# A change to a kernel

A Trainium2 kernel in raw Bass. Each change is traced through the code before it is run; then its result is given, and at the end why.

## The inputs

From the reference program:

~~~python
D_MODEL = 4096
BATCH = 1
SEQ = 256
DEPTH = 1
DEC_BATCH = 1
DEC_SEQ = 32
PAST_LEN = 128
CHUNK = 64
N_META = 16
EPS = 1e-6
V_HEAD = 128
QK_NOPE = 128
QK_ROPE = 64
Q_LORA = 1536
KV_LORA = 512
MLA_HEADS = (D_MODEL // 2) // V_HEAD
MLA_WIDTH = MLA_HEADS * V_HEAD
ATTN_SCALE = (QK_NOPE + QK_ROPE) ** -0.5
ROPE_THETA = 10000.0
Q_BLOCK = 128
ML_DV = 512
ML_DQK = 256
ML_HEADS = (D_MODEL // 2) // ML_DV
ML_WIDTH = ML_HEADS * ML_DV
ML_BLOCK = 16
D_MIX = MLA_WIDTH + ML_WIDTH
OFF_CQ = 0
OFF_CKV = OFF_CQ + Q_LORA
OFF_KPE = OFF_CKV + KV_LORA
OFF_MQ = OFF_KPE + QK_ROPE
OFF_MK = OFF_MQ + ML_HEADS * ML_DQK
OFF_MV = OFF_MK + ML_HEADS * ML_DQK
OFF_MO = OFF_MV + ML_WIDTH
OFF_MI = OFF_MO + ML_WIDTH
OFF_MF = OFF_MI + ML_HEADS
OFF_ZA = OFF_MF + ML_HEADS
OFF_ZB = OFF_ZA + MLA_WIDTH
IN_COLS = OFF_ZB + ML_WIDTH
kernel_name = 'hymba_mla_mlstm_streaming_step'
_drawn_inputs = setup_inputs
def setup_inputs(seed: int = 0) -> dict:
    key = jax.random.key(seed)
    ks = jax.random.split(key, 24)
    nrm = lambda k, shape, s=1.0: s * jax.random.normal(k, shape, jnp.float32)
    gain = lambda k, shape: 1.0 + 0.02 * jax.random.normal(k, shape, jnp.float32)
    return {
        'x_prompt': nrm(ks[0], (BATCH, SEQ, D_MODEL)),
        'x_sample': nrm(ks[1], (DEC_BATCH, DEC_SEQ, D_MODEL)),
        'cache_ckv': nrm(ks[2], (DEC_BATCH, PAST_LEN, KV_LORA)),
        'cache_kpe': nrm(ks[3], (DEC_BATCH, PAST_LEN, QK_ROPE)),
        'state_C': nrm(ks[4], (DEC_BATCH, ML_HEADS, ML_DQK, ML_DV), 0.1),
        'state_n': nrm(ks[5], (DEC_BATCH, ML_HEADS, ML_DQK), 0.5),
        'state_m': nrm(ks[6], (DEC_BATCH, ML_HEADS)),
        'meta_tokens': nrm(ks[7], (N_META, D_MODEL)),
        'norm_gain': gain(ks[8], (D_MODEL,)),
        'w_in': nrm(ks[9], (D_MODEL, IN_COLS), D_MODEL ** -0.5),
        'b_igate': nrm(ks[10], (ML_HEADS,), 0.1),
        'b_fgate': 3.0 + nrm(ks[11], (ML_HEADS,), 0.1),
        'q_a_norm': gain(ks[12], (Q_LORA,)),
        'w_q_up': nrm(ks[13], (Q_LORA, MLA_HEADS * (QK_NOPE + QK_ROPE)), Q_LORA ** -0.5),
        'q_nope_norm': gain(ks[14], (QK_NOPE,)),
        'q_rope_norm': gain(ks[15], (QK_ROPE,)),
        'kv_a_norm': gain(ks[16], (KV_LORA,)),
        'k_rope_norm': gain(ks[17], (QK_ROPE,)),
        'w_kv_up': nrm(ks[18], (KV_LORA, MLA_HEADS * (QK_NOPE + V_HEAD)), KV_LORA ** -0.5),
        'k_nope_norm': gain(ks[19], (QK_NOPE,)),
        'ml_out_norm': gain(ks[20], (ML_HEADS, ML_DV)),
        'w_out': nrm(ks[21], (D_MIX, D_MODEL), D_MIX ** -0.5),
    }
def setup_inputs(seed=0):
    import zlib
    import numpy as np
    out = dict(_drawn_inputs(seed))
    spreads = {}
    factors = {'q_a_norm': 8.0,
     'q_nope_norm': 8.0,
     'q_rope_norm': 8.0,
     'kv_a_norm': 2.787,
     'k_rope_norm': 2.83,
     'k_nope_norm': 8.0,
     'ml_out_norm': 8.0}
    for name, (base, spread) in spreads.items():
        noise = np.random.default_rng([zlib.crc32(name.encode()), seed]).standard_normal(out[name].shape)
        drawn = base * np.exp(spread * noise) if base else spread * noise
        out[name] = __import__('jax').numpy.asarray(drawn.astype(out[name].dtype))
    for name, factor in factors.items():
        out[name] = (out[name] * factor).astype(out[name].dtype)
    return out
~~~

## The kernel

This version passes the check below. Parts that the changes do not touch are left out, as marked.

~~~python
from contextlib import ExitStack
import concourse.bass as bass
import numpy as np
from concourse import mybir
D_MODEL = 4096
SEQ, DEC, PAST, N_META = 256, 32, 128, 16
KV_LORA, Q_LORA, ROPE = 512, 1536, 64
MLA_HEADS, NOPE, V_HEAD = 16, 128, 128
ML_HEADS, DQK, DV = 4, 256, 512
OFF_CQ = 0
OFF_CKV = OFF_CQ + Q_LORA
OFF_KPE = OFF_CKV + KV_LORA
# ... lines 13 to 23 left out
P = 128
NT = N_META + SEQ + DEC
NQ = SEQ + DEC
NKV = NT + PAST
C_SAMPLE = N_META + SEQ
KT = D_MODEL // P
KQ = Q_LORA // P
KC = KV_LORA // P
TOK = [(0, 128), (128, 128), (256, 48)]
TAIL = C_SAMPLE - 256
X_TOK = [(0, 112), (112, 96), (208, 96)]
WIDE = 72
NKX = NKV + N_META
PROB = [(0, N_META + P), (256, C_SAMPLE), (560, NKX - 256)]
PROB_COLS = 864
QT = [(0, 128), (128, 128), (256, 32)]
MQT = [(0, 112), (112, 128), (240, 48)]
X_ROW = 320
CK_ROW = 448
ROW_GAP = 32
SQUARE = 32
Y_BLOCKS = NQ // SQUARE
Y_LAST = 4
LATENT_GAP = 16
MLW = [(0, 288), (288, 176), (464, 48)]
LAST = NT - 64
ML_KEYS = [np.arange(0, P), np.arange(P, 2 * P), np.tile(np.arange(LAST, NT), 2)]
SCRATCH = 1024
ML_ZERO = 4
# ... lines 53 to 99 left out
def use(phase, bank, nth=0, i=0):
    before, uses = BASE[phase]
    return before[bank] + nth + i * uses[bank]
# ... lines 103 to 112 left out
CONST_COLS = _n
CONST_FIRST = 128 + 112 + G_ROWS
def shape_constants(inputs):
# ... lines 116 to 139 left out
    for (c0, _), s, (at, width) in zip(TOK, ML_KEYS, MLW):
# ... lines 141 to 143 left out
    barred = np.zeros((3, NQ + NKX), np.float32)
    for r, (q0, q1, k0) in enumerate(((0, CHUNK, N_META + CHUNK), (P, P + CHUNK, N_META + P + CHUNK), (SEQ, NQ, 256))):
# ... lines 146 to 150 left out
    for at, name in ((G_X, "norm_gain"), (G_QA, "q_a_norm"), (G_KVA, "kv_a_norm"), (G_MLO, "ml_out_norm"),
                     (G_QN, "q_nope_norm"), (G_KN, "k_nope_norm"), (G_N0, "state_n")):
        rows = np.asarray(inputs[name]).reshape(-1, P)
        t[:, at:at + len(rows)] = rows.T
    for at, name in ((G_QR, "q_rope_norm"), (G_KR, "k_rope_norm")):
# ... lines 156 to 158 left out
def hymba_step(nc, x_prompt, x_sample, cache_ckv, cache_kpe, state_C, state_n, state_m, meta, norm_gain,
# ... lines 160 to 166 left out
    with ctx:
        def keep(stack):
            return lambda name, shape, dt=f32: stack.enter_context(nc.sbuf_tensor(name, shape, dt))
        def sem(name):
            return ctx.enter_context(nc.semaphore(name))
# ... lines 172 to 175 left out
        con = sb("con", [P, CONST_COLS])
# ... lines 177 to 183 left out
        keep(pt)("attnT_", [P, MLA_HEADS - 2, NQ])
        ksh0 = keep(pt)("ksh0", [P, 2 * NQ], f32r)
# ... lines 186 to 190 left out
        def c(name, rows=P):
            a, w = CONST_AT[name]
            return con[0:rows, a:a + w]
        ident, blockones, rot, dup = c("ident"), c("blockones"), c("rot"), c("dup", 72)
        cosT, sinT, G = c("cos"), c("sin"), c("gains")
        px = ExitStack()
        keep(px)("row_gap", [P, ROW_GAP])
        xhi_ = keep(px)("xhi", [P, KT, X_ROW], f32r)
        xlo_ = keep(px)("xlo", [P, KT, X_ROW], f32r)
        xhi, xlo = xhi_[:, :, 0:NT], xlo_[:, :, 0:NT]
        mhi, mlo = xhi_[:, :, N_META:NT], xlo_[:, :, N_META:NT]
        mask = con[:, CONST_AT["cos"][0]:CONST_AT["cos"][0] + 512]
        p1 = ExitStack()
        xt = keep(p1)("xt", [P, 3, D_MODEL])
        p1.close()
        p2 = ExitStack()
        sb2 = keep(p2)
        sb2("latent_gap", [P, LATENT_GAP])
        cqhi = sb2("cqhi", [P, KQ, X_ROW], f32r)[:, :, 0:NQ]
# ... lines 210 to 220 stand in the diff
        sqb = keep(ps)("sqb", [P, 3 * NQ])
        rsb = keep(ps)("rsb", [P, 3 * NQ])
        ps.close()
        sqr = sb2("sqr", [P, 3 * NQ], f32r)
        rsr = sb2("rsr", [P, 3 * NQ], f32r)
        rope1 = sb2("rope1", [P, NT])
        rope2 = sb2("rope2", [P, NT])
        qrot = sb2("qrot", [P, NQ])
        nmax = sb2("nmax", [P, 3])
        psum_ = sb2("psumrow", [P, 3])
        pinv = sb2("pinv", [P, 3])
        gsc = sb2("gsc", [P, 3])
        pa = ExitStack()
        prob = keep(pa)("prob", [P, PROB_COLS])
        probT = keep(pa)("probT", [P, 608])
        pa.close()
        pb = ExitStack()
        keep(pb)("prob_", [P, PROB_COLS])
# ... lines 239 to 245 stand in the diff
        qsh, qsl = rsr[:, :].rearrange("p (t n) -> p t n", t=3), cqsl
        ksh = (ksh0[:, 0:NKV], ksh1[:, :])
# ... lines 248 to 250 left out
        rs3 = rsb[:, :].rearrange("p (t n) -> p t n", t=3)
        rs2 = rsb[:, :].rearrange("p (t n) -> p t n", t=2)
        kpr = kn[:, 0, 0:NT]
        kpe_n = kn[:, 1, 0:NT]
# ... lines 255 to 261 left out
        sb3 = keep(p3)
        hT = sb3("hT", [P, 16, NQ])
        kwh = sb3("kwh", [P, 4, DQK], f32r)
        kwl = sb3("kwl", [P, 2, DQK], f32r)
        vth = sb3("vth", [P, 3, DV], f32r)
        vtl = sb3("vtl", [P, 3, DV], f32r)
        E = sb3("E", [P, 464 + WIDE])
        Pth = sb3("Pth", [P, 464 + WIDE], f32r)
        Ptl = sb3("Ptl", [P, 464 + WIDE], f32r)
        Mb = sb3("Mb", [P, NT + 1])
        Mh = sb3("Mh", [P, NT + 1])
        rows = {n: sb3(n, [ML_HEADS, NT + 1]) for n in ("bsum", "Mrow")}
        rows_ = {n: sb3(n, [P, NT + w]) for n, w in (("crow", 64), ("mrow", 1))}
        rows.update({n: rows_[n][0:ML_HEADS, :] for n in rows_})
        ccol = sb3("ccol", [P, 3, ML_HEADS])
        emcol = sb3("emcol", [P, 3, ML_HEADS])
        wi = sb3("wi", [P, DEC])
        nML = sb3("nML", [P, 2])
        wtmp = sb3("wtmp", [P, 4])
        decay = sb3("decay", [P, 1])
        qw = sb3("qw", [P, 2, WIDE])
        C0 = sb3("C0", [P, 2, DV])
        Cout = sb3("Cout", [P, 4, DV])
        nrow = sb3("nrow", [1, 2 * DQK])
        n0row = sb3("n0row", [1, DQK])
        dsb = sb3("dsb", [P, 3])
        dinv = sb3("dinv", [P, 3])
        hss = sb3("hss", [P, 3])
        hfac = sb3("hfac", [P, 3])
        hn = sb3("hn", [P, 3, DV])
        rows.update({n: hn[0:ML_HEADS, t, 0:NT + 1] for t, n in enumerate(("ig", "xf", "lf"))})
        pm = ExitStack()
        mqT = keep(pm)("mqT", [P, 2, NT])
        mkD = keep(pm)("mkT", [P, 2, NT + 64])
# ... lines 296 to 309 left out
        bank = [ctx.enter_context(nc.psum_tensor(f"bank{b}", [P, 512], f32)) for b in range(8)]
        full = [sem(f"bank{b}_full") for b in range(8)]
        free = [sem(f"bank{b}_free") for b in range(8)]
# ... lines 313 to 317 left out
        const_in, ident_in, eps_set = sem("const_in"), sem("ident_and_gains_in"), sem("eps_set")
# ... lines 319 to 328 left out
        kp_st, rope_zero, qn_zero, barred_in, kp_rows, ck_out, ck_tail_out, kp_out = (sem(n) for n in (
            "kpe_stored", "rope_zeroed", "qn_zeroed", "barred_in", "kpe_rows", "ckv_out", "ckv_tail_out", "kpe_out"))
        gsc_d, ones_d = sem("scaled_gains"), sem("ones_rounded")
        cq_sqh, cq_sql, q_sqh, q_sql, k_sqh, k_sql = (sem(n) for n in (
            "cq_square_hi", "cq_square_lo", "q_square_hi", "q_square_lo", "k_square_hi", "k_square_lo"))
        q_sq, q_rs, q_fin = (sem(n) for n in ("q_squares", "q_rstd", "q_normed"))
# ... lines 335 to 340 stand in the diff
        mask_in, gb_in = sem("mask_in"), sem("gate_bias_in")
        r_v, r_abs, r_e, r_l, r_c, r_em = (sem(n) for n in ("row_vec", "row_abs", "row_exp", "row_ln", "ccol_done", "emcol_done"))
# ... lines 343 to 363 left out
        def store_y(eng, g, i, f, w):
            s, cs = slice(SQUARE * i, SQUARE * i + SQUARE), ds(g * 512 + P * i + f, w)
            eng.dma_start(y_p[0, :, cs].rearrange("(j c) f -> c j f", c=SQUARE),
                          ytok[s, 0:SEQ // SQUARE, f:f + w]).then_inc(y_out, 16)
            eng.dma_start(y_s[0, :, cs], ytok[s, SEQ // SQUARE, f:f + w]).then_inc(y_out, 16)
        block = ctx.enter_context(nc.Block())
        @block.sync
        def _(sp):
# ... lines 372 to 406 left out
            def first_tables(n):
                if n == 0:
                    sp.dma_start(con[:, CONST_FIRST:CONST_COLS], consts[:, CONST_FIRST:CONST_COLS]).then_inc(const_in, 16)
# ... lines 410 to 423 left out
                    sp.dma_start(cacher[:, 576:640], cache_kpe[0]).then_inc(cache_in, 16)
            group(KT // 2, OFF_CQ + 512, between=first_tables)
# ... lines 426 to 436 stand in the diff
                dst = raw[:, n % RAW_SLOTS, 0:8 * 72].rearrange("p (k c) -> p k c", k=8)
                load(b, n % RAW_SLOTS, dst[:, :, 0:ROPE], w_in_t[:, 8 * n:8 * n + 8, OFF_KPE:OFF_KPE + ROPE])
                load(b, n % RAW_SLOTS, dst[:, :, ROPE:72], w_in_t[:, 8 * n:8 * n + 8, OFF_MI:OFF_MI + 8])
            def turn_rows(phase, i, n):
# ... lines 441 to 443 left out
                for a in range(0, P, 32):
                    z = a + 32 if a % 64 == 0 else a - 32
                    sp.dma_start(qrot[a:a + 32, :], qp[z:z + 32, :]).then_inc(rot_in, 16)
# ... lines 447 to 457 left out
            def first_rows(m):
                if m == 2:
                    sp.wait_ge(kp_rows, 1)
                    sp.wait_ge(free[7], use("latent", 7, 2) + 1)
# ... lines 462 to 492 left out
            def ml(b0, h):
# ... lines 494 to 500 left out
                def values(n):
# ... lines 502 to 509 left out
                    if n == 12 and h == 0:
                        sp.wait_ge(r_v, 9)
                        sp.dma_start(m_p.rearrange("a h -> h a"), rows["mrow"][:, C_SAMPLE - 1:C_SAMPLE]).then_inc(m_out, 16)
# ... lines 513 to 563 left out
        def landed(before, local, extra=0, dmas=1):
# ... lines 565 to 568 left out
        def ml_keys(row, t):
            at = (0, P, LAST)[t]
# ... lines 571 to 581 left out
        def steps(n, now, after, hooks=lambda k: None):
# ... lines 583 to 594 left out
        def _(act):
# ... lines 596 to 656 left out
            def ckv_hooks(k):
# ... lines 658 to 664 left out
                if k == 16:
                    act.wait_ge(free[4], use("ckv", 4) + 1)
                    nc.scalar.activation(rs3[:, 0, :], rs3[:, 0, :], ACT.Ln).then_inc(cq_rs, 1)
                    act.wait_ge(cq_rs, 1)
                    nc.scalar.activation(rs3[:, 0, :], rs3[:, 0, :], ACT.Exp, scale=-0.5).then_inc(cq_rs, 1)
                if 18 <= k < 18 + KQ:
                    t = k - 18
                    act.wait_ge(cq_n, t + 1)
                    nc.scalar.copy(cqhi[:, t, :], cqraw[:, t, :]).then_inc(cq_hi, 1)
# ... lines 674 to 685 left out
            def latent_norm(k):
                if k == 4:
                    rstd(rs2[:, 0, 0:NT], bank[5][:, 0:NT], 1.0 / KV_LORA, 5, use("latent", 5), ck_rs)
                if k == 6:
                    act.wait_ge(full[4], use("latent", 4) + 1)
                    nc.scalar.copy(ckhi[:, :, NT:NKV], bank[4][:, :].rearrange("p (t n) -> p t n", t=KC))\
                      .then_inc(ck_hi, 1)
                if k == 7:
                    for t in range(KC):
                        act.wait_ge(ck_n, t + 1)
                        nc.scalar.copy(ckhi[:, t, 0:NT], ckvf[:, t, :]).then_inc(ck_hi, 1)
# ... lines 697 to 703 left out
            def q_square_hi(phase, i, n):
                if n == 0:
                    act.wait_ge(ck_n, KC)
# ... lines 707 to 713 left out
            def k_square_hi(phase, i, n, t):
                b = (3, 0)[t]
                act.wait_ge(free[b], use(phase, b, (0, 1)[t], i) + 1)
                nc.scalar.activation(ksh[t], kn[:, t, 0:NKV], ACT.Square).then_inc(k_sqh, 1)
            def pair_end(phase, i, n):
                k_square_hi(phase, i, n, 0)
                act.wait_ge(full[2], use(phase, 2, 1, i) + 1)
                nc.scalar.copy(vt[:, 2:4, :], bank[2][:, :].rearrange("p (a c) -> p a c", a=2)).then_inc(free[2], 1)
                k_square_hi(phase, i, n, 1)
            def latent(k):
                if k == 12:
                    act.wait_ge(free[6], use("latent", 6, 2) + 1)
                    act.dma_start(ckv_p[0, 256:272, :], orow[0:TAIL, 0:512]).then_inc(ck_tail_out, 16)
                    act.dma_start(ckv_s[0, :, :], orow[TAIL:48, 0:512]).then_inc(ck_tail_out, 16)
# ... lines 728 to 733 stand in the diff
                    for t, b in ((0, 4), (1, 5)):
                        act.wait_ge(full[b], use("latent", b, 1) + 1)
                        nc.scalar.copy(orow[:, 512 * t:512 * t + 512], bank[b][:, :]).then_inc(free[b], 1)
                    act.wait_ge(free[4], use("latent", 4, 1) + 1)
                    act.dma_start(ckv_p[0, 0:128, :], orow[:, 0:512]).then_inc(ck_out, 16)
                    act.wait_ge(free[5], use("latent", 5, 1) + 1)
                    act.dma_start(ckv_p[0, 128:256, :], orow[:, 512:1024]).then_inc(ck_out, 16)
            steps(PAIR_UNITS, pair_units(0), pair_units(1), latent)
# ... lines 742 to 744 left out
            def k_rstd(phase, i, j):
                for t in range(2):
# ... lines 747 to 754 stand in the diff
                    act.wait_ge(full[7], use(phase, 7, h, i) + 1)
                for t, (b, c0, n) in enumerate(((4, 0, P), (4, 144, P), (5, 0, DEC))):
                    act.wait_ge(mx, 3 * hh + (2, 2, 3)[t])
                    at, w = PROB[t]
                    nc.scalar.activation(prob[0:n, at:at + w], bank[b][0:n, c0:c0 + w], ACT.Exp,
                                         bias=nmax[0:n, t:t + 1], accum_out=psum_[0:n, t:t + 1])\
                      .then_inc((ex, free[4], free[5])[t], 1)
            def pt_main(phase, i, j, h):
                hh = 2 * j + h
                act.wait_ge(full[6], use(phase, 6, 1 + h, i) + 1)
                nc.scalar.copy(probT[:, 0:320], bank[6][:, 0:320]).then_inc(free[6], 1)
            def attn_evict(phase, i, j, h):
                act.wait_ge(full[5], use(phase, 5, 2 + h, i) + 1)
                nc.scalar.copy(attnT[:, ds(2 * j + h, 1), :], bank[5][:, 0:NQ]).then_inc(free[5], 1)
            def attention(phase, i, j):
# ... lines 770 to 775 stand in the diff
                        pt_main(phase, i, j, 0)
                        exps(phase, i, j, 1)
# ... lines 778 to 796 left out
            def qk_evict(phase, i, h):
                for ct in (0, 2):
                    act.wait_ge(full[ct], use(phase, ct, 0, i) + 1)
                    if ct == 0:
                        nc.scalar.copy(mqT[:, 0, N_META:NT], bank[0][:, N_META:NT]).then_inc(free[0], 1)
                    else:
                        nc.scalar.mul(mkT[:, 0, :], bank[2][:, 0:NT], DQK ** -0.5).then_inc(free[2], 1)
            def mv_evict(phase, nth, i, h):
                for ct in (0, 2):
                    act.wait_ge(full[ct], use(phase, ct, nth, i) + 1)
                    nc.scalar.copy(mvT[:, ct, :], bank[ct][:, 0:NT]).then_inc(free[ct], 1)
# ... lines 808 to 826 left out
            def mlstm(phase, i, h):
                def hooks(k):
                    if k == 3:
                        act.wait_ge(full[4], use(phase, 4, 0, i) + 1)
                        nc.scalar.copy(Mb[:, :], bank[4][:, 0:NT + 1]).then_inc(free[4], 1)
# ... lines 832 to 835 left out
                        nc.scalar.activation(decay[:, :], Mb[:, NT:NT + 1], ACT.Exp,
                                             bias=nML[:, 1:2]).then_inc(dec_d, 1)
# ... lines 838 to 852 left out
                    if k == 8:
                        act.wait_ge(p_d, h + 1)
                        nc.scalar.copy(Pth[:, :], E[:, :]).then_inc(ph_d, 1)
                    if k == 9:
                        for t, b, nth in ((0, 6, 1), (1, 7, 1), (2, 4, 1)):
                            act.wait_ge(full[b], use(phase, b, nth, i) + 1)
                            nc.scalar.copy(vth[:, t, :], bank[b][:, :]).then_inc(vth_d, 1)
# ... lines 860 to 928 left out
        def _(dve):
            tt, ts_, stt = nc.vector.tensor_tensor, nc.vector.tensor_scalar, nc.vector.scalar_tensor_tensor
            nc.vector.memset(epsc[:, :], EPS).then_inc(eps_set, 1)
            dve.wait_ge(ident_in, 16)
            ts_(ones_r[:, :], ident, 0.0, 1.0, ALU.mult, ALU.add).then_inc(ones_d, 1)
# ... lines 934 to 941 left out
            def x_tile(k):
                b = 4 + k % 4
                dve.wait_ge(xhi_d, k + 1)
                stt(xlo[:, k, :], bank[b][:, 0:NT], G[:, G_X + k:G_X + k + 1], xhi[:, k, :].bitcast(f32),
                    ALU.mult, ALU.subtract).then_inc(free[b], 1)
# ... lines 947 to 956 left out
            def row_squares(k):
                if k == 0:
                    dve.wait_ge(xsq, 3 * SQ_PARTS)
                    dve.wait_ge(ident_in, 16)
# ... lines 961 to 967 left out
                if k == 10:
                    dve.wait_ge(full[4], use("rms", 4) + 1)
                    ts_(vB[:, :], bank[4][:, 0:NT], 1.0 / D_MODEL, EPS, ALU.mult, ALU.add).then_inc(free[4], 1)
                    dve.wait_ge(free[4], use("rms", 4) + 1)
                    ts_(eB, vB[:, :], EPS, None, ALU.mult).then_inc(eB_d, 1)
# ... lines 973 to 976 left out
            dve.wait_ge(const_in, 16)
            ts_(gsc[:, 0:1], G[:, G_QN:G_QN + 1], ATTN_SCALE, None, ALU.mult).then_inc(gsc_d, 1)
            ts_(gsc[:, 1:2], G[:, G_QR:G_QR + 1], ATTN_SCALE, None, ALU.mult).then_inc(gsc_d, 1)
            dve.wait_ge(gsc_d, 2)
            ts_(gsc[:, 2:3], G[:, G_QT:G_QT + 1], ATTN_SCALE, None, ALU.mult).then_inc(gsc_d, 1)
            nc.vector.tensor_copy(blockones_r[:, :], blockones).then_inc(ones_d, 1)
            nc.vector.memset(qn_[:, 2 * NQ:SEQ + NQ + WIDE], 0.0).then_inc(qn_zero, 1)
            ts_(rope1[:, 0:P], rot, G[:, G_KR:G_KR + 1], None, ALU.mult).then_inc(gsc_d, 1)
            def cq_square_lo(t):
                dve.wait_ge(cq_sq, t + 1)
                dve.wait_ge(cq_sqh, t + 1)
                tt(cqsl[:, t % 3, :], sq3[:, t % 3, :], cqsh[:, t % 2, :].bitcast(f32), ALU.subtract).then_inc(cq_sql, 1)
            def ckv_hooks(k):
# ... lines 990 to 996 left out
                if 17 <= k < 17 + KQ + 1:
# ... lines 998 to 1003 left out
                    if t > 0:
                        dve.wait_ge(cq_hi, t)
                        tt(cqlo[:, t - 1, :], cqraw[:, t - 1, :], cqhi[:, t - 1, :].bitcast(f32),
                           ALU.subtract).then_inc(cq_lo, 1)
# ... lines 1008 to 1016 left out
            def latent_norm(k):
                if k == 5:
                    dve.wait_ge(ck_rs, 1)
                    for t in range(KC):
                        stt(ckvf[:, t, :], ckvf[:, t, :], G[:, G_KVA + t:G_KVA + t + 1], rs2[:, 0, 0:NT],
                            ALU.mult, ALU.mult).then_inc(ck_n, 1)
                if k == 6:
                    dve.wait_ge(ck_hi, 1)
# ... lines 1025 to 1033 stand in the diff
            def latent(k):
                if k == 0:
                    for t in range(KC):
                        dve.wait_ge(ck_hi, t + 2)
                        tt(cklo[:, t, 0:NT], ckvf[:, t, :], ckhi[:, t, 0:NT].bitcast(f32),
                           ALU.subtract).then_inc(ck_lo, 1)
                if k == 2:
                    dve.wait_ge(full[6], use("latent", 6) + 1)
                    nc.vector.tensor_copy(kpr, bank[6][:, 0:NT]).then_inc(free[6], 1)
                if k == 7:
                    dve.wait_ge(full[7], use("latent", 7, 1) + 1)
                    tt(rope2[:, :], bank[7][:, 0:NT], sinT, ALU.mult).then_inc(free[7], 1)
# ... lines 1046 to 1055 stand in the diff
                    nc.vector.tensor_copy(kout[0:48, 128:192], bank[7][0:48, 128:192]).then_inc(free[7], 1)
            def q_evict(phase, i, n):
                for t in range(3):
                    dve.wait_ge(full[t], use(phase, t, 0, i) + 1)
                    dst = qn[:, t, :] if t < 2 else qp[:, :]
                    nc.vector.tensor_copy(dst, bank[t][:, 0:NQ]).then_inc(free[t], 1)
            def q_norm(phase, i, n):
# ... lines 1063 to 1066 left out
                stt(rope2[:, 0:NQ], qrot[:, :], gsc[:, 2:3], c("turn"), ALU.mult, ALU.mult).then_inc(qp_s, 1)
                stt(rope1[:, 0:NQ], qp[:, :], gsc[:, 1:2], cosT[:, N_META:NT], ALU.mult, ALU.mult).then_inc(qp_c, 1)
            def q_square_lo(n):
                for t in range(3):
                    dve.wait_ge(q_sq, 3 * n + t + 1)
                    dve.wait_ge(q_sqh, 3 * n + t + 1)
                    tt(qsl[:, t, :], sq3[:, t, :], qsh[:, t, :].bitcast(f32), ALU.subtract).then_inc(q_sql, 1)
            def k_square_lo(n):
                for t in range(2):
                    dve.wait_ge(k_sq, 2 * n + t + 1)
                    dve.wait_ge(k_sqh, 2 * n + t + 1)
                    tt(ksl[:, t, :], sq2[:, t, :], ksh[t].bitcast(f32), ALU.subtract).then_inc(k_sql, 1)
            def q_scale(n):
                for t in range(2):
                    dve.wait_ge(q_rs, 3 * n + t + 1)
                    stt(qn[:, t, :], qn[:, t, :], gsc[:, 0:1], rs3[:, t, :], ALU.mult, ALU.mult).then_inc(q_fin, 1)
            def k_evict(phase, i, n, t):
                b = (3, 0)[t]
                dve.wait_ge(full[b], use(phase, b, (0, 1)[t], i) + 1)
                nc.vector.tensor_copy(kn[:, t, 0:NKV], bank[b][:, 0:NKV]).then_inc(free[b], 1)
# ... lines 1087 to 1089 left out
            def first_pair(k):
# ... lines 1091 to 1093 left out
                if k == KQ - 1:
                    q_evict("bulk0", 0, 0)
                    dve.wait_ge(full[6], use("latent", 6, 2) + 1)
# ... lines 1097 to 1128 left out
                nc.vector.tensor_copy(probT[0:48, 512:608], bank[7][0:48, 320:416]).then_inc(free[7], 1)
            def attention(phase, i, j):
                def hooks(k):
                    if k == 1:
# ... lines 1133 to 1138 stand in the diff
                        inverse(phase, i, j, 0)
                    if k == 8:
# ... lines 1141 to 1144 left out
                    if k == KQ - 1 and phase == "step":
# ... lines 1146 to 1165 left out
            def qk_evict(phase, i, h):
                for ct in (1, 3):
                    dve.wait_ge(full[ct], use(phase, ct, 0, i) + 1)
                    if ct == 1:
                        tt(mqT[:, 1, N_META:NT], bank[1][:, N_META:NT], rB[:, N_META:NT], ALU.mult).then_inc(free[1], 1)
                    else:
                        stt(mkT[:, 1, :], bank[3][:, 0:NT], DQK ** -0.5, rB[:, :], ALU.mult, ALU.mult).then_inc(free[3], 1)
            def qk_scale(phase, i, h):
                dve.wait_ge(free[0], use(phase, 0, 0, i) + 1)
                tt(mqT[:, 0, N_META:NT], mqT[:, 0, N_META:NT], rB[:, N_META:NT], ALU.mult).then_inc(ml_r, 1)
# ... lines 1176 to 1189 left out
            def row_hooks(k):
                if k == 1:
                    qk_scale("ml0qk", 0, 0)
                if k == 3:
                    dve.wait_ge(gb_in, 48)
                    dve.wait_ge(full[4], use("rows", 4) + 1)
                    ts_(R["ig"][:, 0:NT], bank[4][0:ML_HEADS, 0:NT], gate_b[:, 0:1], None, ALU.add).then_inc(free[4], 1)
                    dve.wait_ge(full[5], use("rows", 5) + 1)
                    ts_(R["xf"][:, 0:NT], bank[5][0:ML_HEADS, 0:NT], gate_b[:, 1:2], None, ALU.add).then_inc(free[5], 1)
                    nc.vector.memset(rows_["crow"][:, :], 0.0).then_inc(r_v, 1)
                if k == 5:
# ... lines 1201 to 1205 left out
                    scan(R["bsum"], R["lf"], 0, C_SAMPLE, 0.0, (ALU.add, ALU.add), R["crow"]).then_inc(r_v, 1)
                    scan(R["bsum"], R["lf"], C_SAMPLE, NT, 0.0, (ALU.add, ALU.add), R["crow"]).then_inc(r_v, 1)
                if k == 6:
                    dve.wait_ge(r_v, 4)
                    tt(R["crow"][:, 0:NT], R["ig"][:, 0:NT], R["bsum"][:, 0:NT], ALU.subtract).then_inc(r_v, 1)
                    dve.wait_ge(r_v, 5)
                    scan(R["Mrow"], R["crow"], 0, C_SAMPLE, 0.0, (ALU.max, ALU.max), R["crow"]).then_inc(r_v, 1)
# ... lines 1213 to 1408 left out
        def _(pe):
            mm, tr = nc.tensor.matmul, nc.tensor.transpose
# ... lines 1411 to 1418 left out
            def fill(phase, b, nth=0, i=0):
                before = use(phase, b, nth, i)
                if not (isinstance(before, int) and before == 0):
                    pe.wait_ge(free[b], before)
# ... lines 1423 to 1535 left out
            def kv_units(n, phase, i, hooks):
                for k in range(KC):
                    slot = (KQ + k) % HL_SLOTS
                    pe.wait_ge(lo_done, U_PAIR + n * PAIR_UNITS + KQ + k + 1)
# ... lines 1540 to 1550 left out
                    for t, c0 in enumerate((0, P, 2 * P, NT)):
# ... lines 1552 to 1557 left out
                        mm(out, ckhi[:, k, cs], vcols(whi), start=k == 0 and half == 0, stop=False,
                           skip_group_check=True)
# ... lines 1560 to 1566 left out
            def q_squares(phase, i, n):
                first = phase == "bulk0"
                for t in range(3):
# ... lines 1570 to 1574 left out
                    mm(bank[b][:, 0:NQ], w, qsl[:, t, :], start=False, stop=True).then_inc(full[b], 1)
            def latent(k):
                if k == 1:
                    pe.wait_ge(free[0], use("narrow", 0) + 1)
                    fill("latent", 6)
                    mm(bank[6][:, 0:NT], dup, nraw[:, :], start=True, stop=True).then_inc(full[6], 1)
                if k == 5:
                    pe.wait_ge(kp_sq, 1)
                    fill("latent", 6, 1)
                    mm(bank[6][:, 0:NT], blockones, sqk0, start=True, stop=True).then_inc(full[6], 1)
                    fill("latent", 7, 1)
                    pe.wait_ge(gsc_d, 4)
                    mm(bank[7][:, 0:NT], rope1[:, 0:P], kpr, start=True, stop=True).then_inc(full[7], 1)
                if k == 8:
                    pe.wait_ge(ck_n, KC)
# ... lines 1590 to 1595 left out
                if k == 10:
                    pe.wait_ge(kp_n, 1)
                    fill("latent", 7, 2)
                    for t, (c0, n) in enumerate(TOK):
                        ins = tr(bank[7][0:n, 64 * t:64 * t + P], kpe_n[:, c0:c0 + n], ident)
                    ins.then_inc(full[7], 1)
            q_units(0, "bulk0", 0, latent)
            pe.wait_ge(ck_lo, KC)
            pe.wait_ge(free[4], use("latent", 4) + 1)
            kv_units(0, "bulk0", 0, lambda k: q_squares("bulk0", 0, 0) if k == KQ + 1 else None)
            def k_squares(phase, i, j):
                for t in range(2):
                    b = 6 + t
                    pe.wait_ge(k_sql, 2 * j + t + 1)
                    fill(phase, b, 0, i)
                    mm(bank[b][:, 0:NKV], ones_r[:, :], ksh[t], start=True, stop=False)
                    mm(bank[b][:, 0:NKV], ones_r[:, :], ksl[:, t, :], start=False, stop=True).then_inc(full[b], 1)
# ... lines 1613 to 1628 stand in the diff
                (a, _), (b, _), (d, _) = PROB
                some = ident[0:WIDE, 0:WIDE]
                tr(bank[6][:, 0:128], prob[:, a:a + P], ident)
                tr(bank[6][:, 128:256], prob[:, b:b + P], ident)
                tr(bank[6][:, 256:256 + WIDE], prob[0:WIDE, d + 176:d + 304], some)
                tr(bank[6][:, 288:288 + WIDE], prob[0:WIDE, d + 48:d + 176], some).then_inc(full[6], 1)
                fill(phase, 7, 1 + h, i)
# ... lines 1636 to 1638 left out
                tr(bank[7][0:48, 384:384 + WIDE], prob[0:WIDE, d:d + 48], some).then_inc(full[7], 1)
            def weighted(phase, i, j, h):
# ... lines 1641 to 1646 left out
                for t, q0, w, at in ((0, 0, 288, 0), (1, 64, 192, 320), (2, 192, 96, 512), (3, 256, 32, 288)):
                    ins = mm(bank[5][:, q0:q0 + w], vt[:, t, vh], probT[:, at:at + w], start=t == 0, stop=t == 3,
                             skip_group_check=True)
                ins.then_inc(full[5], 1)
            def attention(phase, i, j):
# ... lines 1652 to 1666 left out
                    if k == 14 and phase == "step":
                        q_squares(phase, i, j + 1)
# ... lines 1669 to 1675 stand in the diff
            for j in range(0, 7):
                q_units(j + 1, "step", j, attention("step", j, j))
                kv_units(j + 1, "step", j, attention("step", j, j))
            group(U_ML, "ml0qk", 0, 0, 0, attention("ml0qk", 0, 7), queries=2, turn=(0, 1, 3, 2))
            def row_hooks(k):
                if k == 1:
                    for b, a in ((4, 64), (5, 68)):
                        fill("rows", b)
                        mm(bank[b][0:WIDE, 0:NT], con[0:72, a:a + WIDE], nraw[:, :], start=True, stop=True)\
# ... lines 1685 to 1699 left out
            def mlstm(phase, i, h):
                blocks = [slice(at, at + w) for at, w in MLW]
                asks = (112, P, WIDE)
                def hooks(k):
# ... lines 1704 to 1736 left out
                    if k == 13:
# ... lines 1738 to 1745 left out
                        for q, (q0, m) in enumerate(MQT):
# ... lines 1747 to 1749 left out
                            for t in range(q + 1):
                                at = MLW[t][0] + q0 - (NQ - MLW[t][1])
# ... lines 1752 to 1761 left out
                    if k in (14, 15):
                        if k == 14:
                            fill(phase, 4, 2, i)
                        for q, (q0, m) in enumerate(MQT):
# ... lines 1766 to 1768 left out
                            for t in range(q + 1):
                                at = MLW[t][0] + q0 - (NQ - MLW[t][1])
# ... lines 1771 to 1822 left out
            for g in range(0, 5):
                group(U_GATE + KT + g * (2 * KT), "gates", 0, g, N_META, b0=4)
                group(U_GATE + 2 * KT + g * (2 * KT), "gates", 0, g, N_META)
            group(U_GATE + 11 * KT, "gate11", 0, 0, N_META, b0=4)
            for g in range(0, 8):
                phase, b0, nth = y_banks(g)
                group(U_OUT + g * KT, phase, 0, nth, N_META, a_hi=mhi, a_lo=mlo, mixed=True, b0=b0,
                      ready=None if g else mix_lo, last=Y_LAST if g == 7 else 0)
        @block.gpsimd
        def _(pool):
            tt, ts_ = nc.gpsimd.tensor_tensor, nc.gpsimd.tensor_scalar
# ... lines 1834 to 1842 stand in the diff
                if t >= 3:
                    pool.wait_ge(cq_ssm, t - 2)
# ... lines 1845 to 1848 left out
            for t in range(KC):
# ... lines 1850 to 1852 left out
            pool.wait_ge(free[6], use("latent", 6) + 1)
            pool.wait_ge(full[5], use("latent", 5) + 1)
            tt(sqk0, kpr, kpr, ALU.mult).then_inc(kp_sq, 1)
            pool.wait_ge(kp_c, 1)
            pool.wait_ge(free[7], use("latent", 7, 1) + 1)
            tt(rope1[:, :], rope1[:, :], rope2[:, :], ALU.add).then_inc(kp_a, 1)
            pool.wait_ge(kp_a, 1)
            pool.wait_ge(kp_rs, 1)
            tt(kpe_n, rope1[:, :], rs2[:, 1, 0:NT], ALU.mult).then_inc(kp_n, 1)
            def q_square(phase, i, n):
                for t in range(3):
                    pool.wait_ge(free[t], use(phase, t, 0, i) + 1)
                    src = qn[:, t, :] if t < 2 else qp[:, :]
                    tt(sq3[:, t, :], src, src, ALU.mult).then_inc(q_sq, 1)
            def k_square(phase, i, n):
                for t, b in ((0, 3), (1, 0)):
# ... lines 1869 to 1871 left out
                    tt(sq2[:, t, :], kn[:, t, 0:NKV], kn[:, t, 0:NKV], ALU.mult).then_inc(k_sq, 1)
            def q_turn(phase, i, n):
                pool.wait_ge(qp_c, n + 1)
                pool.wait_ge(qp_s, n + 1)
# ... lines 1876 to 1884 stand in the diff
                        pool.wait_ge(inv_d, 4 * j + 2 * h + 1 + t // 2)
                    n = DEC if t == 2 else P
                    ts_(prob[0:n, at:at + w], prob[0:n, at:at + w], pinv[0:n, t:t + 1], None, ALU.mult).then_inc(pn, 1)
# ... lines 1888 to 1904 left out
            ts_(vtl[:, 2, :], con[:, 0:512], 0.0, None, ALU.mult).then_inc(ml_zero, 1)
# ... lines 1906 to 1947 left out
def kernel(**inputs):
# ... lines 1949 to 1952 left out
    table, mask, barred = shape_constants(inputs)
    for name, a in [(n, inputs[n]) for n in _INS] + [("shape_table", table), ("mlstm_mask", mask),
# ... lines 1955 to 1957 left out
        args.append(nc.dram_tensor(f"in_{name}_dram", a.shape, mybir.dt.from_np(a.dtype),
                                   kind="ExternalInput").ap())
    for i, shape in enumerate(_OUTS):
        args.append(nc.dram_tensor(f"out_{i}_dram", shape, mybir.dt.float32, kind="ExternalOutput").ap())
# ... lines 1962 to 1964 left out
~~~

## The check

Each version is built for the chip and then run in the instruction-level simulator with its race detector on. The run must end, and the outputs must be finite and agree with the reference within bounds. A version can fail by a data race, a semaphore race, a deadlock, NaN or inf, wrong values, a read of memory that it has not written, or a refusal by the build. The simulator fills memory that was never written with NaN and refuses most reads of bytes that still belong to an earlier tile.

## Change 1, to the kernel above

~~~diff
--- before.py
+++ after.py
@@ -210,11 +210,13 @@
         cqlo = sb2("cqlo", [P, KQ, X_ROW], f32r)[:, :, 0:NQ]
         ckhi = sb2("ckhi", [P, KC, CK_ROW], f32r)[:, :, 0:NKV]
         cklo = sb2("cklo", [P, KC, CK_ROW], f32r)[:, :, 0:NKV]
-        kpe2 = [sb2(f"kpe{h}", [P, NKX]) for h in range(2)]
+        kboth = sb2("kboth", [P, NKX], f32r)
+        krest = [sb2(f"krest{h}", [P, NKX], f32r) for h in range(2)]
         qn_ = sb2("qn", [P, SEQ + NQ + WIDE])
         qn = qn_[:, 0:2 * NQ].rearrange("p (h n) -> p h n", h=2)
         qp = sb2("qp", [P, NQ])
-        qpm = [sb2(f"qpm{h}", [P, SEQ + WIDE]) for h in range(2)]
+        qboth = [sb2(f"qboth{h}", [P, SEQ + WIDE], f32r) for h in range(2)]
+        qhead = [sb2(f"qhead{h}", [P, SEQ + WIDE], f32r) for h in range(2)]
         kn = sb2("kn", [P, 2, NKX])
         vt = sb2("vt", [P, 4, 2 * V_HEAD])
         ps = ExitStack()
@@ -239,7 +241,10 @@
         ksh1 = keep(pb)("ksh1", [P, NKV], f32r)
         pb.close()
         ckvf = sb2("ckvf", [P, KC, NT])
+        bar_k, bar_q = sb2("bar_k", [P, NKX]), qrot
         p2.close()
+        kpf, qpf = qn_[:, 0:NKX], rope2[:, 0:NQ]
+        own = [slice(0, 64), slice(64, P)]
         cqraw = attnT
         cqsh = ksh0[:, :].rearrange("p (t n) -> p t n", t=2)
         cqsl = sqr[:, :].rearrange("p (t n) -> p t n", t=3)
@@ -335,6 +340,7 @@
         k_sq, k_rs, k_fin = (sem(n) for n in ("k_squares", "k_rstd", "k_normed"))
         qp_c, qp_a, qp_fin = (sem(n) for n in ("qpe_cos", "qpe_added", "qpe_normed"))
         qp_s, rot_in = sem("qpe_sin"), sem("qpe_turned_in")
+        qp_hi, qp_lo, bar_d = (sem(n) for n in ("qpe_hi", "qpe_rest", "barred_rounded"))
         mx, ex, pn, pt_d = (sem(n) for n in ("neg_max", "exp_first", "probs_normed", "probT_minor"))
         inv_d = sem("prob_inverse")
         pt_zero, prob_zero, ml_zero = sem("probT_zeroed"), sem("prob_zeroed"), sem("mlstm_zeroed")
@@ -426,11 +432,11 @@
             group(2 * (KT // 2), OFF_CQ + 2 * 512, between=cache_rows)
             def barred_rows(n):
                 if n == 0:
-                    sp.wait_ge(rope_zero, 4)
+                    sp.wait_ge(rope_zero, 1)
                 if n in (0, 2):
-                    h, r = ((0, 64), (1, 0))[n // 2]
-                    sp.dma_start(qpm[h][r:r + 3, 0:NQ], barred[:, 0:NQ]).then_inc(barred_in, 16)
-                    sp.dma_start(kpe2[h][r:r + 3, :], barred[:, NQ:NQ + NKX]).then_inc(barred_in, 16)
+                    r = (64, 0)[n // 2]
+                    sp.dma_start(bar_q[r:r + 3, :], barred[:, 0:NQ]).then_inc(barred_in, 16)
+                    sp.dma_start(bar_k[r:r + 3, :], barred[:, NQ:NQ + NKX]).then_inc(barred_in, 16)
             group(U_CKV // 2, OFF_CKV, between=barred_rows)
             for n in range(NAR_UNITS // 2):
                 b = U_NAR // 2 + n
@@ -728,6 +734,10 @@
                     q_square_hi("bulk0", 0, 0)
                 if k == 7:
                     rstd(rs2[:, 1, 0:NT], bank[6][:, 0:NT], 1.0 / ROPE, 6, use("latent", 6, 1), kp_rs)
+                if k == 10:
+                    act.wait_ge(free[7], use("latent", 7) + 1)
+                    act.wait_ge(kp_st, 2)
+                    nc.scalar.copy(kboth[:, :], kpf).then_inc(kp_st, 1)
                 if k == 14:
                     q_rstd("bulk0", 0, 0)
                 if k == 9:
@@ -747,8 +757,15 @@
                     b = 6 + t
                     if t == 0:
                         act.wait_ge(q_fin, 2 * j + 2)
-                        act.wait_ge(qp_fin, 2 * j + 2)
+                        act.wait_ge(qp_fin, j + 1)
                     rstd(rs2[:, t, :], bank[b][:, 0:NKV], 1.0 / NOPE, b, use(phase, b, 0, i), k_rs)
+            def q_rope_hi(j):
+                act.wait_ge(qp_fin, j + 1)
+                act.wait_ge(rope_zero, 1 + 6)
+                for h in range(2):
+                    nc.scalar.copy(qboth[h][own[h], 0:NQ], qpf[own[h], :]).then_inc(qp_hi, 1)
+                for h in range(2):
+                    nc.scalar.copy(qhead[h][own[h], 0:NQ], qpf[own[h], :]).then_inc(qp_hi, 1)
             def exps(phase, i, j, h):
                 hh = 2 * j + h
                 if not (isinstance(j, int) and j == 0 and h == 0):
@@ -770,6 +787,8 @@
                 def hooks(k):
                     if k == 2:
                         k_rstd(phase, i, j)
+                    if k == 3:
+                        q_rope_hi(j)
                     if k == 6:
                         exps(phase, i, j, 0)
                     if k == 10:
@@ -1025,9 +1044,13 @@
                     tt(cklo[:, :, NT:NKV], bank[4][:, :].rearrange("p (t n) -> p t n", t=KC),
                        ckhi[:, :, NT:NKV].bitcast(f32), ALU.subtract).then_inc(free[4], 1)
                     dve.wait_ge(full[7], use("latent", 7) + 1)
-                    dve.wait_ge(rope_zero, 4)
-                    nc.vector.tensor_copy(kpe2[0][0:64, NT:NKV], bank[7][0:64, 0:PAST]).then_inc(kp_st, 1)
-                    nc.vector.tensor_copy(kpe2[1][64:P, NT:NKV], bank[7][64:P, 0:PAST]).then_inc(free[7], 1)
+                    dve.wait_ge(rope_zero, 1)
+                    nc.vector.tensor_copy(kpf[:, NT:NKV], bank[7][:, 0:PAST]).then_inc(free[7], 1)
+                    dve.wait_ge(rope_zero, 1 + 6)
+                    dve.wait_ge(barred_in, 64)
+                    for h, r in ((0, 64), (1, 0)):
+                        nc.vector.tensor_copy(qhead[h][r:r + 3, 0:NQ], bar_q[r:r + 3, :]).then_inc(bar_d, 1)
+                        nc.vector.tensor_copy(krest[h][r:r + 3, :], bar_k[r:r + 3, :]).then_inc(bar_d, 1)
             steps(NAR_UNITS, narrow_units, pair_units(0), latent_norm)
             dve.wait_ge(full[0], use("narrow", 0) + 1)
             tt(nraw[:, :], bank[0][0:72, 0:NT], rB[0:72, :], ALU.mult).then_inc(free[0], 1)
@@ -1046,10 +1069,14 @@
                     stt(rope1[:, :], kpr, G[:, G_KR:G_KR + 1], cosT, ALU.mult, ALU.mult).then_inc(kp_c, 1)
                 if k == 9:
                     dve.wait_ge(kp_n, 1)
-                    nc.vector.tensor_copy(kpe2[0][0:64, 0:NT], kpe_n[0:64, :]).then_inc(kp_st, 1)
-                    nc.vector.tensor_copy(kpe2[1][64:P, 0:NT], kpe_n[64:P, :]).then_inc(kp_st, 1)
-                    nc.vector.tensor_copy(kpe2[0][0:64, NKV:NKX], kpe_n[0:64, 0:N_META]).then_inc(kp_st, 1)
-                    nc.vector.tensor_copy(kpe2[1][64:P, NKV:NKX], kpe_n[64:P, 0:N_META]).then_inc(kp_st, 1)
+                    dve.wait_ge(free[7], use("latent", 7) + 1)
+                    nc.vector.tensor_copy(kpf[:, 0:NT], kpe_n[:, :]).then_inc(kp_st, 1)
+                    nc.vector.tensor_copy(kpf[:, NKV:NKX], kpe_n[:, 0:N_META]).then_inc(kp_st, 1)
+                if k == 11:
+                    dve.wait_ge(kp_st, 3)
+                    for h in range(2):
+                        tt(krest[h][own[h], :], kpf[own[h], :], kboth[own[h], :].bitcast(f32), ALU.subtract)\
+                            .then_inc(kp_st, 1)
                 if k == 11:
                     dve.wait_ge(full[7], use("latent", 7, 2) + 1)
                     nc.vector.tensor_copy(kout[:, 0:128], bank[7][:, 0:128]).then_inc(kp_rows, 1)
@@ -1133,6 +1160,11 @@
                         q_scale(j)
                     if k in (2, 3):
                         k_norm(j, k - 2)
+                    if k == 4:
+                        for h in range(2):
+                            dve.wait_ge(qp_hi, 4 * j + h + 1)
+                            tt(qboth[h][own[1 - h], 0:NQ], qpf[own[h], :], qboth[h][own[h], 0:NQ].bitcast(f32),
+                               ALU.subtract).then_inc(qp_lo, 1)
                     if k == 5:
                         maxima(phase, i, j, 0)
                     if k == 6:
@@ -1613,16 +1645,20 @@
             def scores(phase, i, j, h):
                 pe.wait_ge(k_fin, 4 * j + 2 * h + 2)
                 fill(phase, 4, h, i)
-                for q0, at, keys in ((0, 0, N_META + P), (P, 144, C_SAMPLE)):
-                    out = bank[4][:, at:at + keys]
-                    mm(out, qn[:, h, q0:q0 + P], kn[:, h, 0:keys], start=True, stop=False)
-                    ins = mm(out, qpm[h][:, q0:q0 + P], kpe2[h][:, 0:keys], start=False, stop=True)
-                ins.then_inc(full[4], 1)
                 fill(phase, 5, h, i)
-                out = bank[5][0:WIDE, 0:NKX - 256]
-                at = h * NQ + SEQ
-                mm(out, qn_[:, at:at + WIDE], kn[:, h, 256:NKX], start=True, stop=False)
-                mm(out, qpm[h][:, SEQ:SEQ + WIDE], kpe2[h][:, 256:NKX], start=False, stop=True).then_inc(full[5], 1)
+                asked = ((bank[4][:, 0:144], slice(0, P), slice(0, N_META + P)),
+                         (bank[4][:, 144:416], slice(P, 2 * P), slice(0, C_SAMPLE)),
+                         (bank[5][0:WIDE, 0:NKX - 256], slice(SEQ, SEQ + WIDE), slice(256, NKX)))
+                for out, qs, ks in asked:
+                    mm(out, qn_[:, h * NQ + qs.start:h * NQ + qs.stop], kn[:, h, ks], start=True, stop=False,
+                       skip_group_check=True)
+                pe.wait_ge(qp_lo, 2 * j + 2)
+                pe.wait_ge(qp_hi, 4 * j + 4)
+                for t, (out, qs, ks) in enumerate(asked):
+                    mm(out, qboth[h][:, qs], kboth[:, ks], start=False, stop=False, skip_group_check=True)
+                    ins = mm(out, qhead[h][:, qs], krest[h][:, ks], start=False, stop=True, skip_group_check=True)
+                    if t:
+                        ins.then_inc(full[3 + t], 1)
             def transposes(phase, i, j, h):
                 pe.wait_ge(pn, 6 * j + 3 * h + 3)
                 fill(phase, 6, 1 + h, i)
@@ -1669,7 +1705,7 @@
                 return hooks
             pe.wait_ge(kp_st, 5)
             pe.wait_ge(free[7], use("latent", 7) + 1)
-            pe.wait_ge(barred_in, 16 * 4)
+            pe.wait_ge(bar_d, 4)
             pe.wait_ge(qn_zero, 1)
             pe.wait_ge(prob_zero, 1)
             pe.wait_ge(pt_zero, 1)
@@ -1834,9 +1870,13 @@
             def apart():
                 pool.sem_inc(passed_pool, 1)
             pool.wait_ge(xsq, 3 * SQ_PARTS)
+            pool.sem_inc(rope_zero, 1)
+            pool.wait_ge(ident_in, 16)
+            pool.wait_ge(const_in, 16)
             for h in range(2):
-                nc.gpsimd.memset(kpe2[h][:, :], 0.0).then_inc(rope_zero, 1)
-                nc.gpsimd.memset(qpm[h][:, :], 0.0).then_inc(rope_zero, 1)
+                for rows_of in (krest[h], qboth[h], qhead[h]):
+                    n = SEQ + WIDE if rows_of is not krest[h] else NKX
+                    ts_(rows_of[:, :], con[:, 0:n], 0.0, None, ALU.mult).then_inc(rope_zero, 1)
             for ct in range(4):
                 pool.wait_ge(free[ct], use("ckv", ct))
             for t in range(KQ):
@@ -1876,9 +1916,7 @@
                 tt(rope1[:, 0:NQ], rope1[:, 0:NQ], rope2[:, 0:NQ], ALU.add).then_inc(qp_a, 1)
                 pool.wait_ge(qp_a, n + 1)
                 pool.wait_ge(q_rs, 3 * n + 3)
-                for h in range(2):
-                    s = slice(64 * h, 64 * h + 64)
-                    tt(qpm[h][s, 0:NQ], rope1[s, 0:NQ], rs3[s, 2, :], ALU.mult).then_inc(qp_fin, 1)
+                tt(qpf, rope1[:, 0:NQ], rs3[:, 2, :], ALU.mult).then_inc(qp_fin, 1)
             def norm_probs(phase, i, j, h):
                 for t, (at, w) in enumerate(PROB):
                     if t != 1:
~~~

### Trace

1. The diff in order:
   - SBUF: `kpe2` becomes `kboth` and `krest[h]`, and `qpm` becomes `qboth[h]` and `qhead[h]`, all f32r. `bar_k` is new after `ckvf`. `bar_q` is `qrot`, `kpf` is `qn_[:, 0:448]`, and `qpf` is `rope2[:, 0:288]`.
   - Semaphores `qp_hi`, `qp_lo`, `bar_d` are added.
   - SP: the barred DMAs go to `bar_q`/`bar_k` after `rope_zero` 1.
   - ACT: `kboth` copy at latent k=10, `qp_fin` wait becomes j+1, `q_rope_hi` at attention k=3.
   - DVE: cache keys go to `kpf`, barred rows are rounded, `kpf` is filled at k=9, `krest` at k=11, `qboth` remainders at attention k=4.
   - PE: `scores` is reordered over banks 4 and 5, and waits `bar_d` 4.
   - Pool: one bare increment, six zeroing `ts_`, and one `qpf` product.

2. Space. The growth is 1792 (`kboth`) plus 2624 (the second query pair), so 4416 bytes below `kn`. `bar_k` sits above `ckvf` and ends 768 bytes above the end of `probT`. The full total needs buffers in left-out lines and cannot be formed.

3. Does `bar_k` overlay anything live? With `ckvf` (4864 bytes) at the address of `prob` (3456), `bar_k` starts 1408 bytes into `probT`, column 352. It is dead after the rounding copies at `latent_norm` k=6. The writer of `pt_zero` is left out, so whether `probT` is zeroed before the barred DMAs is not shown. This stays a small open risk.

4. Zeroing. `ts_(rows_of[:, :], con[:, 0:n], 0.0, ...)` reads at most 448 constant columns, after `ident_in` and `const_in`. SBUF operands on Pool are legal. Counts: 1 + 2*3 = 7, and ACT and DVE wait `1 + 6`. SP waits 1, which Pool raises before its table waits.

5. Barred rows. Four DMAs give 64, and DVE waits 64. Head 0 copies rows 64:67 and head 1 rows 0:3, each within one partition range, making `bar_d` 4. `qrot` is reused by `turn_rows`, whose source `qp` is evicted by a later DVE instruction. Its own waits are left out.

6. Is every column of `kpf` written before it is read? NT:NKV comes from bank 7 (304:432), 0:NT at k=9 (0:304), and NKV:NKX at k=9 (432:448), on all 128 rows. `kp_st` is 2 after k=9. ACT waits 2 and `free[7]`, then raises it to 3. DVE waits 3 and raises it to 5, and PE waits 5. The counts agree, and ACT k=10 needs only DVE k=9, so no cycle forms.

7. `q_evict("bulk0", 0, 0)` overwrites `qn` at k=11. The `kp_st` 3 wait covers ACT's read if `latent(11)` comes first on DVE. The call inside `first_pair` is in lines 1091 to 1093, left out, so this order is not visible.

8. Query split, pair j=0. Pool writes `qpf` and makes `qp_fin` 1; ACT waits j+1 = 1. ACT raises `qp_hi` to 4: `qboth[0]`, `qboth[1]`, `qhead[0]`, `qhead[1]`. DVE waits 1, then 2, and writes the remainder into `own[1 - h]`. Both inputs start in the same quadrant, so no two-quadrant SBUF input pair arises. The shifted output is in another quadrant, which the Trainium skill's "VectorE: DVE Perf Modes" treats only as a held start. PE waits `qp_lo` 2 and `qp_hi` 4. At j=3 the numbers are 4, 13, 14, 8, 16; at j=7 they are 8, 29, 30, 16, 32.

9. Can the next pair overwrite `rope2` while ACT still reads it for `qhead`? DVE itself waits only for `qp_hi` 4j+2. PE needs 4j+4 before it raises `full[4]`, and DVE's `maxima` at k=5 consumes those scores before a later `q_norm`. The same chain, through `mx` and ACT's `exps`, protects `qboth` and `qhead` from the next pair's writes. The `q_norm` waits are in left-out lines, but this path orders the reuse as far as shown.

10. Algebra. `qboth` with `kboth` gives high·high plus rest·high; `qhead` with `krest` gives high·rest plus the barred term. The rope part of the score is complete.

11. Now the PSUM order in `scores`. Entries 0 and 1 of `asked` are `bank[4][:, 0:144]` and `bank[4][:, 144:416]`; entry 2 is in bank 5. The first loop issues `start=True` for all three:
   - trip 0: queries 0:128, start, writes bank 4 columns 0:144 and sets their bits;
   - trip 1: queries 128:256, start, writes columns 144:416;
   - trip 2: start in bank 5, columns 0:192.
   
   Do the bits of columns 0:144 survive trip 1? Both outputs cover all 128 partitions, so all four quadrants. The Trainium skill's "PSUM — Partial Sum Buffer" says a starting matmul clears the written bits over the whole 2 KiB bank in the quadrants written, leaving the data. Trip 1 therefore clears the bits of columns 0:144.

12. The second loop, t=0: `mm(out, qboth[h][:, qs], kboth[:, ks], start=False, ...)` lands on columns 0:144 with clear bits. By the same rule it overwrites and sets the bits, and `qhead` with `krest` then adds. The nope product `qn·kn` for queries 0:128 is lost. At t=1 the bits of 144:416 are still set, so the sum is right; bank 5 has one group and is right too.

13. Does anything restore it? The removed code finished group 0 with its `stop=True` before group 1 started, so clearing bits did no harm there. The new code opens group 1 between group 0's start and its additions. `skip_group_check=True` on every call silences the group check and does not alter the bits. `fill` only waits. The loss repeats for each h and each of the eight pairs, on every schedule.

14. Size of the effect. The missing term is the 128-wide normed product, with `q_nope_norm` and `k_nope_norm` gains multiplied by 8. It dominates the softmax for the first 128 prompt queries. The maximum is taken from the same bank, so the exponentials stay finite, and the barred rows still mask. The result is a finite but very different attention for prompt tokens 0 to 127, which flows into y.

15. Weighing: the open points (`probT` zeroing under `bar_k`, order within `first_pair`, total space) rest on unseen lines and are only possible. The cleared bits in bank 4 are certain on every schedule. The forecast is a run that should end with finite but wrong values in the prompt output.

Verdict before the run: it gives wrong values (chance of passing: 3 in 100).

### Result

The version failed with a data race.

~~~text
RaceCondition: Single-core race (core 0)
WRITE(qn) without proper synchronization with prior op READ(qn) which is DVE instruction #280, but this WRITE is only synchronized with DVE instructions through #277.
Prior Instruction I-6334 : DVE TensorTensor wait:S[kpe_stored]>=3 out=[dt.float32r@krest0_set:[[448, 64], [1, 448]]] in=[dt.float32@qn_set:[[616, 64], [1, 448]], dt.float32@kboth_set:[[448, 64], [1, 448]]] op=AluOpType.subtract  update:S[kpe_stored]++1
Current Instruction I-6340 : DVE TensorCopy wait:S[bank0_full]>=6 out=[dt.float32@qn_set:[[616, 128], [1, 288]]] in=[dt.float32@bank0_set:[[512, 128], [1, 288]]]  update:S[bank0_free]++1
~~~

## Trying a fix

The message pairs two DVE instructions. I-6334, number 280, is the `krest[0]` subtraction: it waits `kp_st` 3 and reads `kpf`, 448 columns of `qn_`. I-6340 is the first copy of `q_evict("bulk0", 0, 0)`, writing 288 columns of `qn`; it is synchronized with DVE only through 277. Step 7 weighed ACT's read, not DVE's own. The change's `kpf` alias and `k == 11` subtraction set this off, because queue order does not finish the read. `q_evict` needs `kp_st` 5, the count after both subtractions; waiting at its first-pair call avoids touching later pairs. Steps 11 to 13 found a second fault: query block 1's `start=True` clears block 0's bits in bank 4. Only the first product in each bank may start.

~~~diff
--- before.py
+++ after.py
@@ -1120,4 +1120,5 @@
                     q_square_lo(0)
                 if k == KQ - 1:
+                    dve.wait_ge(kp_st, 5)
                     q_evict("bulk0", 0, 0)
                     dve.wait_ge(full[6], use("latent", 6, 2) + 1)
@@ -1650,6 +1651,6 @@
                          (bank[4][:, 144:416], slice(P, 2 * P), slice(0, C_SAMPLE)),
                          (bank[5][0:WIDE, 0:NKX - 256], slice(SEQ, SEQ + WIDE), slice(256, NKX)))
-                for out, qs, ks in asked:
-                    mm(out, qn_[:, h * NQ + qs.start:h * NQ + qs.stop], kn[:, h, ks], start=True, stop=False,
+                for t, (out, qs, ks) in enumerate(asked):
+                    mm(out, qn_[:, h * NQ + qs.start:h * NQ + qs.stop], kn[:, h, ks], start=t != 1, stop=False,
                        skip_group_check=True)
                 pe.wait_ge(qp_lo, 2 * j + 2)
~~~

Both subtractions precede `q_evict` on DVE, as the instruction numbers show, so `kp_st` reaches 5 without depending on the waiting call. In bank 4 the first start clears the bits; block 1 then overwrites columns 144:416 and sets its own, so all later products add. No tile or count changes. The risk left is in unseen lines: `q_norm` waits, the `probT` zeroing under `bar_k`, and later tiles over the moved buffers. A pass is somewhat more likely than not. Chance of passing: 62 in 100.

The patched version passed the check.

The run confirms that the build and the race detector accept the patched version and that its outputs agree with the reference; it was not run on a chip. `dve.wait_ge(kp_st, 5)` cures the race on the first pair, and later pairs gain no wait. The split of keys and queries stays whole. No run tested either hunk alone, so the need for `start=t != 1` rests on the PSUM rule.

## Why change 1 failed

The rule that decides the case comes from the message: for the check, a DVE write over bytes that an earlier DVE instruction reads must be ordered after that read by semaphore waits, its own or a chain through other engines, or by an explicit drain, and queue order alone does not count. Before the change, the rope keys had tensors of their own in `kpe2`, so no rope key was read out of `qn` before the first eviction.

On a chip the pair looks harmless. By the held model in "VectorE: DVE Perf Modes", the h=1 subtraction reads from quadrant 2 after quadrant 0, and the `kout` copy writes from quadrant 0 after quadrant 2. Each starts only when earlier Vector work has finished. The page calls this a model.

The rule for bank 4 is that two groups open at once in one bank and the same quadrants may have only one start between them, on the first matmul issued there. The removed code ended each group before it started the next.

The trace in hindsight. Step 7 stood at the right place and asked the wrong question. It said "The `kp_st` 3 wait covers ACT's read if `latent(11)` comes first on DVE", and so weighed only ACT's read and the issue order. The two DVE subtractions that read `kpf` were left out, although step 6 had counted their increments to 5. The printed `q_evict` waits only for `full[t]`, and the printed wait for 5 was on PE. Lines 1091 to 1093 and the matmuls behind `full[0]` are left out; the message settles that no wait there covered the read, since the write was ordered only through 277. The message shows the order that step 7 left open, and the race exists in that order.

Step 15 then called the order within `first_pair` merely possible and ranked bank 4 first, so its forecast of a run that ends with wrong values was false: the race stopped the run. Steps 11 to 13 do follow from the PSUM page, but `scores` runs after this eviction, so no run showed the wrong values.

To carry over. When a change stores temporary data in a buffer that a later phase evicts into, list every reader of the temporary, those on the evicting engine included, and check that the first overwrite is ordered after each of those reads, by a wait of its own, through waits on other engines or by an explicit drain.
